# A change to a kernel

A Trainium2 kernel in raw Bass. Each change is traced through the code before it is run; then its result is given, and at the end why.

## The inputs

From the reference program:

~~~python
D_MODEL = 1024
BATCH = 1
SEQ = 256
DEPTH = 1
DEC_BATCH = 8
DEC_SEQ = 1
PAST_LEN = 2048
PAGE_SIZE = 128
GLA_HEADS = 4
GLA_KEY_WIDTH = D_MODEL // 2
GLA_VAL_WIDTH = D_MODEL
GLA_DK = GLA_KEY_WIDTH // GLA_HEADS
GLA_DV = GLA_VAL_WIDTH // GLA_HEADS
GLA_GATE_RANK = 16
GLA_GATE_TAU = 16.0
GLA_CHUNK = 64
RG_WIDTH = D_MODEL
RG_BLOCKS = 8
RG_BLOCK_W = RG_WIDTH // RG_BLOCKS
CONV_W = 4
RG_C = 8.0
N_BRANCH = 2
N_IN = 2 * GLA_KEY_WIDTH + 2 * GLA_VAL_WIDTH + GLA_GATE_RANK + RG_WIDTH + N_BRANCH * D_MODEL
N_EXPERTS = 32
TOP_K = 4
D_EXPERT = D_MODEL
SWIGLU_LIMIT = 7.0
SWIGLU_ALPHA = 1.702
MOE_BLOCK = 128
DEEPNORM_ALPHA = (2.0 * DEPTH) ** 0.25
DEEPNORM_BETA = (8.0 * DEPTH) ** -0.25
LN_EPS = 1e-5
kernel_name = 'gla_rglru_moe_deepnorm_step'
~~~

The reference program's inputs, by name, type and shape:

~~~text
x_prompt: float32 [1, 256, 1024]
x_sample: float32 [8, 1, 1024]
state_gla: float32 [1, 8, 4, 128, 256]
state_rglru: float32 [1, 8, 1024]
state_conv: float32 [1, 8, 3, 1024]
ln1_g: float32 [1, 1024]
ln1_b: float32 [1, 1024]
w_in: float32 [1, 1024, 6160]
gla_w_a2: float32 [1, 16, 512]
gla_b_a: float32 [1, 512]
gla_norm_g: float32 [1, 1024]
rg_conv_w: float32 [1, 4, 1024]
rg_conv_b: float32 [1, 1024]
rg_w_a: float32 [1, 8, 128, 128]
rg_b_a: float32 [1, 1024]
rg_w_x: float32 [1, 8, 128, 128]
rg_b_x: float32 [1, 1024]
rg_lambda: float32 [1, 1024]
b_merge: float32 [1, 2048]
w_branch: float32 [1, 2, 1024, 1024]
w_o: float32 [1, 1024, 1024]
ln2_g: float32 [1, 1024]
ln2_b: float32 [1, 1024]
router_w: float32 [1, 1024, 32]
router_b: float32 [1, 32]
moe_w_gu: float32 [1, 32, 1024, 2048]
moe_b_gu: float32 [1, 32, 2048]
moe_w_down: float32 [1, 32, 1024, 1024]
moe_b_down: float32 [1, 32, 1024]
~~~

## The kernel

This version passes the check below. Parts that the changes do not touch are left out, as marked.

~~~python
from contextlib import ExitStack
import concourse.bass as bass
from concourse import mybir
F32 = mybir.dt.float32
BF16 = mybir.dt.bfloat16
F32R = mybir.dt.float32r
I32 = mybir.dt.int32
ALU = mybir.AluOpType
ACT = mybir.ActivationFunctionType
AX_X = mybir.AxisListType.X
P = 128
D = 1024
NB = D // P
SEQ, DEC = 256, 8
T = SEQ + DEC
H, DK, DV = 4, 128, 256
# ... lines 17 to 22 left out
E = 32
SPLITS = 3
CAP = 64
PAIRS = E // 2
PASSES = -(-T // CAP)
F = D
ALPHA = 2.0 ** 0.25
EPS = 1e-5
LIMIT, SWISH = 7.0, 1.702
TILES = [(0, P), (P, P), (2 * P, DEC)]
NT = len(TILES)
# ... lines 34 to 46 left out
def mixer_jobs():
    jobs = ["low"] + [f"z{n}" for n in range(H)]
    jobs += [f"k{n}" for n in range(H)] + [f"q{n}" for n in range(H)]
    jobs += [f"xr{n}" for n in range(NB)] + ["v0", "v1"]
    for n in range(NB):
# ... lines 52 to 64 stand in the diff
    q0, k0, v0, g0 = 0, H * DK, 2 * H * DK, 2 * H * DK + D
    low0 = g0 + D
    xr0 = low0 + RANK
    m0 = xr0 + D
# ... lines 69 to 78 left out
    add_tiles("b1", w_branch[0, 1], 0, NB)
    add_tiles("b0", w_branch[0, 0], 0, NB)
    add_tiles("wo", w_o[0], 0, NB)
# ... lines 82 to 88 left out
    with ExitStack() as ctx:
        def sb(name, shape, dt=F32):
            return ctx.enter_context(nc.sbuf_tensor(name, shape, dt))
        def ps(name, shape):
            return ctx.enter_context(nc.psum_tensor(name, shape, F32))
        def sem(name):
            return ctx.enter_context(nc.semaphore(name))
# ... lines 96 to 109 left out
        arena = sb("arena", [P, 10 * SLOT])
        def slot(i, first=0, size=SLOT):
            return arena[:, i * SLOT + first:i * SLOT + first + size]
        def blocks(ap, n):
            return ap.rearrange("p (n t) -> p n t", n=n)
# ... lines 115 to 136 left out
        otok = slot(8, 0, NT * D).rearrange("p (t n) -> p t n", t=NT)
        mgla = blocks(slot(3), NB)
        mrg = blocks(slot(5), NB)
        oT = blocks(slot(4), NB)
        merged = blocks(slot(2), NB)
# ... lines 142 to 150 stand in the diff
        HF = F // 2
        x_flat = x_in[:, :, :].rearrange("p n t -> p (n t)")
        eo = x_flat[:, 0:D]
        wpick = x_flat[:, D:D + NT * 2 * CAP].rearrange("p (t c) -> p t c", t=NT)
        pick = x_flat[:, D + 384:D + 384 + NT * CAP].bitcast(BF16).rearrange("p (t c) -> p t c", t=NT)
# ... lines 156 to 159 left out
        xparts = [[slot(0, (3 * t + part) * HF, HF).bitcast(BF16) for part in range(3)] for t in range(2)]
# ... lines 161 to 166 left out
        def con(name):
            a, w = PACK[name]
            return consts[:, a:a + w]
        conv_w, conv_b = blocks(con("conv_w"), NB), con("conv_b")
        router_w = blocks(con("router_w"), NB)
        ident = sb("ident", [P, P])
        before = sb("before", [P, P])
        ones = sb("ones", [P, P])
# ... lines 175 to 180 left out
        rb = sb("rb", [P, E])
        Sg = sb("Sg", [P, H, DV])
        Se = slot(9, 256, H * DV).rearrange("p (h v) -> p h v", h=H)
        vdec = vtok[0:64, 2, 0:2 * DV]
        kdec = kdt[0:64, 2, 0:2 * DK]
# ... lines 186 to 192 stand in the diff
        sp_ = sb("sp_", [P, 5, NB])
        st = sb("st", [P, NT, H, 6])
        mv = sb("mv", [P, NT, H, 2])
        rs = sb("rs", [P, 2, NT * H])
        st1 = sb("st1", [P, NT, 2, 6])
        mv1 = sb("mv1", [P, NT, 2])
        rs1 = sb("rs1", [P, 2, NT])
        outs = sb("outs", [P, NOUT])
        lg = sb("lg", [P, NT, E])
# ... lines 202 to 204 left out
        cum2 = sb("cum2", [P, NT, E])
        sel = sb("sel", [P, NT, E])
# ... lines 207 to 213 stand in the diff
        NRX = (PASSES + 1) * E
        routes = slot(5, NT * D, 2 * NT * NRX)
        rankx = routes[:, 0:NT * NRX].rearrange("p (t e) -> p t e", t=NT)
        wtx = routes[:, NT * NRX:2 * NT * NRX].rearrange("p (t e) -> p t e", t=NT)
        keep3 = sb("keep3", [P, NT * E])
        which = sb("which", [3 * E, CAP])
# ... lines 220 to 223 left out
        ob = ps("ob", [P, 2, 512])
        GATE, UP, DOWN, ACTT = (pool4[:, i, :] for i in range(4))
        GATH, SCAT, SCAT2 = ub, ob, ub
        FIN = [[ub[:, 0, :], ub[:, 1, :]], [ob[:, 0, :], ob[:, 1, :]], [GATE[0:DEC, :], UP[0:DEC, :]]]
        tile_in = [sem(f"tile_in{i}") for i in range(4)]
        filled = [sem(f"filled{i}") for i in range(4)]
        drained = [sem(f"drained{i}") for i in range(4)]
        x_hi, x_lo, w_hi, w_lo = (sem(n) for n in ("x_hi", "x_lo", "w_hi", "w_lo"))
# ... lines 232 to 238 stand in the diff
        stored_early = sem("stored_early")
        pool_c = sem("pool_c")
        dve = sem("dve_step")
        act = sem("act_step")
        conv_done, rg_exp, rg_root, rg_rooted, rg_done = (sem(n) for n in ("conv_done", "rg_exp", "rg_root", "rg_rooted", "rg_done"))
        z_abs, z_min, z_ln, b_done, b_exp, gla_in = (sem(n) for n in ("z_abs", "z_min", "z_ln", "b_done", "b_exp", "gla_in"))
        gsig = sem("gsig")
        o_full, o_read, u_full, s_done, sg_read = (sem(n) for n in ("o_full", "o_read", "u_full", "s_done", "sg_read"))
# ... lines 247 to 253 stand in the diff
        dn_in = [sem(f"dn_in{k}") for k in range(NB)]
        gu_used, dn_used = sem("gu_used"), sem("dn_used")
# ... lines 256 to 262 stand in the diff
        picked, wpicked = sem("picked"), sem("wpicked")
        gath_done, xg_ready = sem("gath_done"), sem("xg_ready")
        gu_read, gclip, sig_done, act_ready = (sem(n) for n in ("gu_read", "gclip", "sig_done", "act_ready"))
        eo_ready, scat_done, scat_read = (sem(n) for n in ("eo_ready", "scat_done", "scat_read"))
        y2_var, y2_std, y2_done, tail = (sem(n) for n in ("y2_var", "y2_std", "y2_done", "tail_step"))
        def bank(name):
            return pool4[:, job[name] % 4, :]
        def open_job(eng, name):
            i = job[name]
            if i >= 4:
                eng.wait_ge(drained[i % 4], i // 4)
        def wait_filled(eng, name):
            eng.wait_ge(filled[job[name] % 4], job[name] // 4 + 1)
        def wait_drained(eng, name):
            eng.wait_ge(drained[job[name] % 4], job[name] // 4 + 1)
        fl = lambda name: filled[job[name] % 4]
        dr = lambda name: drained[job[name] % 4]
        def raw_block(p):
            i, half = tile_of[split_jobs[p]]
# ... lines 282 to 288 left out
            def done(self, ins):
                ins.then_inc(self.s, 1)
                self.n += 1
            def settle(self):
                self.eng.wait_ge(self.s, self.base + self.n)
# ... lines 294 to 306 left out
        def _(sp):
# ... lines 308 to 338 left out
            for i, t in enumerate((2, 0, 1)):
                first, rows = TILES[t]
# ... lines 341 to 345 left out
        def _(pool):
# ... lines 347 to 378 left out
            for b in range(4):
                pool.dma_start(dstate[b].rearrange("p (h v) -> p h v", h=H),
                               state_gla[0, b].rearrange("h p v -> p h v")).then_inc(dst_in[b], 16)
            pool.wait_ge(pool_c, 15)
            def state_load(b):
                i = b % 4
                pool.wait_ge(dst_out[i], 16)
                pool.dma_start(dstate[i].rearrange("p (h v) -> p h v", h=H),
                               state_gla[0, b].rearrange("h p v -> p h v")).then_inc(dst_in[i], 16)
            for b in range(4):
                pool.wait_ge(d_done, b + 1)
                pool.wait_ge(od_full, b + 1)
# ... lines 391 to 395 left out
            for b in range(4, DEC):
                pool.wait_ge(d_done, b + 1)
                pool.wait_ge(od_full, b + 1)
                pool.dma_start(gla_sample[0, b].rearrange("h p v -> p h v"),
                               dstate[b % 4].rearrange("p (h v) -> p h v", h=H)).then_inc(dst_out[b % 4], 16)
            pool.wait_ge(s_done, NCH * H)
# ... lines 402 to 411 stand in the diff
            wait_drained(pool, "wo7")
# ... lines 413 to 436 stand in the diff
        def _(pe):
            mm = nc.tensor.matmul
            def project(name, stage=0):
                p = split_of[name]
                pe.wait_ge(w_hi, p + 1)
                pe.wait_ge(w_lo, p + 1)
                open_job(pe, name)
                h, l = wh[p % SPLITS], wl[p % SPLITS]
                for k in range(NB):
                    if name in ("k0", "b10", "b00", "wo0"):
                        pe.wait_ge(x_lo, stage * NB + k + 1)
                    for w, x in ((h, xh[:, k, :]), (h, xl[k]), (l, xh[:, k, :])):
                        last = mm(bank(name)[:, 0:T], w[:, k, :], x, start=(k == 0 and w is h and x is not xl[k]),
                                  stop=(k == NB - 1 and w is l))
                last.then_inc(fl(name), 1)
            def turn(name, pieces):
                open_job(pe, name)
                for out, in_ in pieces:
                    rows = in_.shape[0]
                    last = nc.tensor.transpose(out, in_, ident[0:rows, 0:rows])
                last.then_inc(fl(name), 1)
# ... lines 458 to 525 left out
            def inter(c, state):
                cols = slice(c * CH, (c + 1) * CH)
                for h in range(2):
                    for head in (h, h + 2):
                        last = mm(place(head, c % 2 * CH), qe[:, head, cols], state[:, head, :], start=False, stop=True,
                                  skip_group_check=True)
# ... lines 532 to 553 left out
            inter(2, Sg).then_inc(sg_read, 1)
            project("m3")
            pe.wait_ge(s_done, 12)
            update(1, 1)
            project("m4")
            pe.wait_ge(s_done, 14)
# ... lines 560 to 565 stand in the diff
                pe.wait_ge(s_done, NCH * H)
                if b:
# ... lines 568 to 575 left out
                for h in range(H):
                    last = mm(ob[32 * h:32 * h + DEC, 0, 0:DV], qd[:, h, b, :],
                              dstate[b % 4][:, h * DV:(h + 1) * DV], start=(b == 0), stop=True,
                              skip_group_check=True)
                last.then_inc(od_full, 1)
# ... lines 581 to 584 left out
            for n in range(NB):
                name = f"ot{n}"
                h, c = n // 2, n % 2
                open_job(pe, name)
                for t, (first, rows) in enumerate(TILES[:2]):
                    nc.tensor.transpose(bank(name)[:, first:first + rows], otok[0:rows, t, n * P:(n + 1) * P], ident[:, :])
                own = slice(32 * h, 32 * h + DEC)
                nc.tensor.transpose(bank(name)[:, SEQ:T], odec[own, c * P:(c + 1) * P], ident[own, own]
# ... lines 593 to 628 stand in the diff
                for s in range(t + 1):
                    mm(bank("rk")[:, t * E:(t + 1) * E], (before16 if s == t else ones16)[:, :], sel16[:, s, :],
                       start=(s == 0), stop=(s == t))
# ... lines 632 to 638 stand in the diff
                            last = mm(GATH[:, n // 4, n % 4 * P:(n % 4 + 1) * P], xparts[t][part][:, n * P:(n + 1) * P],
                                      pick[:, t, :], start=(t == 0 and part == 0), stop=(t == NT - 1 and part == 2))
                last.then_inc(gath_done, 1)
            def turn_weights(done):
                for t, (first, rows) in enumerate(TILES):
# ... lines 644 to 653 stand in the diff
                    mm(out[:, c * P:(c + 1) * P], yacc[:, 4 * s + c, first:first + rows], ident[:, :],
                       start=(c == 0), stop=False)
            def body(it, pair, final=False):
                for j in range(2):
                    n = it * 2 + j
                    if j == 0:
                        pe.wait_ge(xg_ready, it + 1)
# ... lines 661 to 666 left out
                    for k in range(NB):
# ... lines 668 to 671 left out
                        last.then_inc(gu_used, 1)
# ... lines 673 to 714 left out
            for t in (2, 0, 1):
                first, rows = TILES[t]
# ... lines 717 to 720 left out
        def _(sc):
# ... lines 722 to 850 left out
            sc.wait_ge(od_full, DEC)
# ... lines 852 to 870 left out
                wait_drained(sc, f"b0{n}")
                high_operand(n, merged)
# ... lines 873 to 919 stand in the diff
                    n = it * 2 + j
                    sc.wait_ge(gclip, n + 1)
                    a(sbuf_, gbuf, ACT.Sigmoid, scale=SWISH).then_inc(sig_done, 1)
                    sc.wait_ge(act_tr, n + 1)
# ... lines 924 to 931 stand in the diff
                        nc.scalar.copy(eo[CAP:2 * CAP, 0:HF], DOWN[0:CAP, :]).then_inc(eo_last, 1)
                        return
                    for s in range(2):
                        last = nc.scalar.copy(eo[j * CAP:(j + 1) * CAP, s * HF:(s + 1) * HF],
                                              DOWN[s * CAP:(s + 1) * CAP, :])
                    last.then_inc(eo_ready, 1)
            body(moe_loops(sc, body), PAIRS - 1, final=True)
            for i, t in enumerate((2, 0, 1)):
                rows = TILES[t][1]
                sc.wait_ge(y2_var, i + 1)
                a(rs1[0:rows, 0, t:t + 1], rs1[0:rows, 0, t:t + 1], ACT.Sqrt).then_inc(y2_std, 1)
        @block.vector
        def _(v):
            me = Steps(v, dve)
            V = nc.vector
            stt, tt, ts = V.scalar_tensor_tensor, V.tensor_tensor, V.tensor_scalar
            def low_operand(k, src, stage):
                v.wait_ge(x_hi, stage * NB + k + 1)
                tt(xl[k], src[:, k, :], xh[:, k, :], ALU.subtract).then_inc(x_lo, 1)
            def late_part(p):
# ... lines 952 to 954 left out
                tt(wl[p % SPLITS][:, :, :], raw_block(p), wh[p % SPLITS][:, :, :], ALU.subtract).then_inc(w_lo, 1)
# ... lines 956 to 1079 left out
            V.tensor_copy(blocks(outs[:, OUT_HS:NOUT], NB), hs[:, :, SEQ:T]).then_inc(small_done, 1)
            v.wait_ge(small_done, 4)
            V.memset(lg[:, :, :], 0.0).then_inc(rg_done, 2)
            for t, (first, rows) in enumerate(TILES[:2]):
                name = f"kt{t}"
                wait_filled(v, name)
                V.tensor_copy(kdt[0:rows, t, :], bank(name)[0:rows, :]).then_inc(dr(name), 1)
# ... lines 1087 to 1090 left out
            for j in range(2):
                own = slice(32 * j, 32 * j + DEC)
                me.done(V.tensor_copy(dmask[own, :], ident[own, own]))
                last = V.tensor_copy(kdec[own, :], bank("kd")[own, 0:2 * DK])
            last.then_inc(dr("kd"), 1)
            wait_filled(v, "sc")
            tt(scs, bank("sc").rearrange("p (g t) -> p g t", t=CH),
# ... lines 1098 to 1103 stand in the diff
            k_row(1)
            me.settle()
            v.wait_ge(gla_in, 5)
            for t in range(2):
                for pair in range(2):
                    at = 8 * t + 4 * pair
                    v.wait_ge(u_full, 2 * t + pair + 1)
                    for h in (2 * pair, 2 * pair + 1):
                        u = ub[:, 0, (h % 2) * DV:(h % 2 + 1) * DV]
                        if t:
                            stt(Se[:, h, :], Sg[:, h, :], ebl[:, h, 2:3], u, ALU.mult, ALU.add).then_inc(s_done, 1)
# ... lines 1115 to 1119 left out
                    for h in (2 * pair, 2 * pair + 1):
                        u = ub[:, 1, (h % 2) * DV:(h % 2 + 1) * DV]
                        c = 2 * t + 1
                        stt(Sg[:, h, :], Se[:, h, :], ebl[:, h, c:c + 1], u, ALU.mult, ALU.add).then_inc(s_done, 1)
# ... lines 1124 to 1140 left out
            for b in range(DEC):
                v.wait_ge(dst_in[b % 4], 16 * (b // 4 + 1))
                v.wait_ge(d_full, b + 1)
                for h in range(H):
# ... lines 1145 to 1150 stand in the diff
                    tt(braw[r, :], braw[r, :], b3[r, :], ALU.subtract).then_inc(b_rest, 1)
                if b + 2 < DEC:
                    k_row(b + 2)
# ... lines 1154 to 1164 left out
            def norm_stats_decode():
# ... lines 1166 to 1169 left out
                ts(rs[:, 0, 2 * H:2 * H + 1], mv[:, 2, 0, 1:2], EPS, None, ALU.add).then_inc(o_var, 1)
# ... lines 1171 to 1175 left out
            for n in range(NB):
# ... lines 1177 to 1186 left out
                tt(merged[:, n, :], bank(f"b1{n}")[:, 0:T], mrg[:, n, :], ALU.mult).then_inc(dr(f"b1{n}"), 1)
# ... lines 1188 to 1190 left out
            for n in range(NB):
                wait_filled(v, f"ot{n}")
                tt(oT[:, n, :], bank(f"ot{n}")[:, 0:T], gT[:, n, :], ALU.mult).then_inc(dr(f"ot{n}"), 1)
# ... lines 1194 to 1197 left out
            for n in range(NB):
                wait_drained(v, f"m{n}")
                wait_drained(v, f"b1{n}")
            for n in range(NB):
# ... lines 1202 to 1204 left out
                tt(merged[:, n, :], merged[:, n, :], mgla[:, n, :], ALU.add).then_inc(dr(f"b0{n}"), 1)
# ... lines 1206 to 1208 left out
            v.wait_ge(x_again, 16)
            for n in range(NB):
# ... lines 1211 to 1231 stand in the diff
            ts(rs1[:, 0, :], mv1[:, :, 1], EPS, None, ALU.add).then_inc(y_var, 1)
# ... lines 1233 to 1261 stand in the diff
            me.settle()
            fourth = mx[:, :, 3:4].to_broadcast([P, NT, E])
            flat = lambda ap: ap[:, :, :].rearrange("p t e -> p (t e)")
            me.done(tt(eq[:, :, :], lg[:, :, :], fourth, ALU.is_equal))
            me.done(tt(cum2[:, :, :], lg[:, :, :], fourth, ALU.is_gt))
# ... lines 1267 to 1274 left out
            for s in (sel16, sel):
                tt(s[:, 0:2, :], cum2[:, 0:2, :], eq[:, 0:2, :], ALU.add).then_inc(sel_done, 1)
                tt(s[0:DEC, 2, :], cum2[0:DEC, 2, :], eq[0:DEC, 2, :], ALU.add).then_inc(sel_done, 1)
            v.wait_ge(sel_done, 4)
            tt(ex[:, :, :], lg[:, :, :], mx[:, :, 0:1].to_broadcast([P, NT, E]), ALU.subtract).then_inc(lg_done, 1)
            me.done(ts(eq[:, :, :], sel[:, :, :], -FAR, FAR, ALU.mult, ALU.add))
            me.settle()
            wait_filled(v, "rk")
            me.done(tt(rankx[:, :, 0:E], eq[:, :, :], bank("rk")[:, 0:NT * E].rearrange("p (t e) -> p t e", e=E), ALU.add))
            V.reduce_max(red[:, 0, 0:1], bank("rk")[:, NT * E:(NT + 1) * E], AX_X).then_inc(dr("rk"), 1)
            me.settle()
            iota4 = iota[:, :].unsqueeze(1).unsqueeze(1).to_broadcast([P, NT, 2, CAP])
            def choose(first):
# ... lines 1288 to 1293 stand in the diff
            v.wait_ge(pool_c, 15)
            def one_hot(first):
# ... lines 1296 to 1307 stand in the diff
            me.done(V.reciprocal(red[:, 3, :], red[:, 1, :]))
            me.settle()
# ... lines 1310 to 1318 stand in the diff
                for j in range(2):
                    n = it * 2 + j
                    e = pair * 2 + j
                    v.wait_ge(gu_used, n * NB + 2 * NB)
                    ts(gbuf, GATE, LIMIT, None, ALU.min).then_inc(gclip, 1)
                    ts(ubuf, UP, LIMIT, -LIMIT, ALU.min, ALU.max).then_inc(gu_read, 1)
# ... lines 1325 to 1334 left out
                    tt(act_s, tbuf, sbuf_, ALU.mult).then_inc(act_ready, 1)
                    if j == 0:
                        v.wait_ge(scat_read, it * 5 + 2)
                        for d in range(4):
                            v.wait_ge(scat_done, it * 5 + 2 + d)
                            y = yacc[:, 2 * d:2 * d + 2, :]
                            tt(y, y, (SCAT, SCAT2)[d % 2][:, :, 0:T], ALU.add).then_inc(scat_read, 1)
# ... lines 1342 to 1348 left out
                        else:
                            v.wait_ge(wpicked, it + 2)
                            v.wait_ge(gath_done, it + 1)
                            choose(bass.ds(it * 2 + 2, 2))
# ... lines 1353 to 1358 stand in the diff
            v.wait_ge(dn_used, n * NB + 2 * NB)
            V.tensor_copy(eo[CAP:2 * CAP, HF:2 * HF], DOWN[CAP:2 * CAP, :]).then_inc(eo_last, 1)
            me.s, me.n, me.base = tail, 0, 0
            v.wait_ge(ln2_in, 32)
            order = (2, 0, 1)
            def stats(i):
# ... lines 1365 to 1372 left out
                ts(rs1[0:rows, 0, t:t + 1], mv1[0:rows, t, 1:2], EPS, None, ALU.add).then_inc(y2_var, 1)
# ... lines 1374 to 1377 left out
            def finish(i):
# ... lines 1379 to 1381 left out
                me.done(V.reciprocal(rs1[0:rows, 1, t:t + 1], rs1[0:rows, 0, t:t + 1]))
                me.settle()
                y = y2[0:rows, t, :]
                stt(y, y, rs1[0:rows, 1, t:t + 1], ln2[0:rows, 1, :], ALU.mult, ALU.add).then_inc(y2_done, 1)
# ... lines 1386 to 1392 stand in the diff
def kernel(**inputs):
    import numpy as np
# ... lines 1395 to 1433 left out
~~~

## The check

Each version is built for the chip and then run in the instruction-level simulator with its race detector on. The run must end, and the outputs must be finite and agree with the reference within bounds. A version can fail by a data race, a semaphore race, a deadlock, NaN or inf, wrong values, a read of memory that it has not written, or a refusal by the build. The simulator fills memory that was never written with NaN and refuses most reads of bytes that still belong to an earlier tile.

## Change 1, to the kernel above

~~~diff
--- before.py
+++ after.py
@@ -52,13 +52,13 @@
         jobs += [f"r{n}", f"i{n}"]
     jobs += [f"v{n}" for n in range(2, NB)] + [f"g{n}" for n in range(NB)]
     jobs += [f"vt{t}{s}" for t in range(2) for s in range(2)] + ["vd"] + ["kt0", "kt1", "kd"] + ["sc"]
-    jobs += [f"m{n}" for n in range(2 * NB)] + [f"b1{n}" for n in range(NB)]
+    jobs += [f"m{n}" for n in range(NB)] + ["cd"] + [f"m{n}" for n in range(NB, 2 * NB)] + [f"b1{n}" for n in range(NB)]
     jobs += [f"ot{n}" for n in range(NB)] + [f"b0{n}" for n in range(NB)]
     jobs += [f"wo{n}" for n in range(6)] + [f"yt{t}0" for t in range(NT)]
     jobs += [f"wo{n}" for n in range(6, NB)] + [f"yt{t}1" for t in range(NT)]
-    jobs += [f"xt{n}" for n in range(4)] + [f"xt{n}" for n in range(4, NB)] + ["lg", "rk"]
+    jobs += ["lg"] + [f"xt{n}" for n in range(3)] + ["rk"] + [f"xt{n}" for n in range(3, NB)]
     return jobs
-def build(nc, xT, w_in, w_branch, w_o, gla_w_a2, rg_w_a, rg_w_x, state_gla, pack, b_gu, ln1_g, ln1_b, ln2_g, ln2_b,
+def build(nc, xT, w_in, w_branch, w_o, gla_w_a2, rg_w_a, rg_w_x, state_gla, pack, b_gu, ln2_g, ln2_b,
           router_b, w_gu, w_down, b_down, y_prompt, y_sample, gla_prompt, gla_sample, small):
     jobs = mixer_jobs()
     job = {n: i for i, n in enumerate(jobs)}
@@ -142,9 +142,9 @@
         x_res = blocks(slot(6), NB)
         yT = blocks(slot(0), NB)
         ytok = slot(8, 0, NT * D).rearrange("p (t n) -> p t n", t=NT)
-        x1 = slot(5, 0, NT * D).rearrange("p (t n) -> p t n", t=NT)
-        x1T = blocks(slot(4), NB)
-        ln1 = slot(7, 0, 2 * D).rearrange("p (a n) -> p a n", a=2)
+        lgs = slot(7, 0, T)
+        rw_b = slot(9, 1800, NB * E).rearrange("p (k e) -> p k e", k=NB)
+        pick0 = slot(2, D, NT * 2 * CAP).rearrange("p (t c) -> p t c", t=NT)
         ln2 = slot(3, 0, 2 * D).rearrange("p (a n) -> p a n", a=2)
         yacc = blocks(slot(4), NB)
         xg = blocks(slot(2, 0, NB * 2 * CAP), NB)
@@ -186,7 +186,6 @@
         odec = otok[:, 2, 0:DV]
         km = slot(9, 1280, 4 * DK)[0:64, :].rearrange("p (a n) -> p a n", a=2)
         dmask = sb("dmask", [64, DEC])
-        rest = [ytok[:, 0, :], ytok[:, 1, :], Sg[:, :, :].rearrange("p h v -> p (h v)")]
         ebl = sb("ebl", [P, H, NCH])
         ebd = sb("ebd", [P, H, DEC])
         qd = keep[:, 0:H * DEC * DEC].rearrange("p (h b c) -> p h b c", h=H, b=DEC)
@@ -207,7 +206,11 @@
         ex = sb("ex", [P, NT, E])
         red = sb("red", [P, 4, NT])
         flag = sb("flag", [P, 1], I32)
-        lgT = slot(6, 1100, T)[0:E, :]
+        stack = sb("stack", [P, E])
+        cdw = sb("cdw", [P, 2 * E])
+        cdv = sb("cdv", [P, 2 * E])
+        affine = sb("affine", [P, 2 * NB])
+        nmr = sb("nmr", [P, NT])
         before16 = sb("before16", [P, P], BF16)
         ones16 = sb("ones16", [P, P], BF16)
         sel16 = sb("sel16", [P, NT, E], BF16)
@@ -232,7 +235,7 @@
         b_rest = sem("b_rest")
         x_again = sem("x_again")
         x_landed, pack_in, low_in, a2_in, gate_in = (sem(n) for n in ("x_landed", "pack_in", "low_in", "a2_in", "gate_in"))
-        ln_in, ln2_in, rb_in, bdn_in = (sem(n) for n in ("ln_in", "ln2_in", "rb_in", "bdn_in"))
+        ln2_in, rb_in, bdn_in = (sem(n) for n in ("ln2_in", "rb_in", "bdn_in"))
         dst_in = [sem(f"dst_in{i}") for i in range(4)]
         dst_out = [sem(f"dst_out{i}") for i in range(4)]
         stored = sem("stored")
@@ -247,7 +250,9 @@
         km_done, d_full, d_done, od_full, od_sb = (sem(n) for n in ("km_done", "d_full", "d_done", "od_full", "od_sb"))
         od_clear = sem("od_clear")
         o_var, o_std, o_norm = (sem(n) for n in ("o_var", "o_std", "o_norm"))
-        y_var, y_std, y_norm, x1_done = (sem(n) for n in ("y_var", "y_std", "y_norm", "x1_done"))
+        y_stat, y_var, y_std, y_rs, y_norm = (sem(n) for n in ("y_stat", "y_var", "y_std", "y_rs", "y_norm"))
+        cdw_done, cd_read, pick0_done, gath0, xg0_dve = (
+            sem(n) for n in ("cdw_done", "cd_read", "pick0_done", "gath0", "xg0_dve"))
         lg_done, ex_done, sel_done, flag_done = (sem(n) for n in ("lg_done", "ex_done", "sel_done", "flag_done"))
         small_done = sem("small_done")
         gu_in = [sem(f"gu_in{k}") for k in range(NB)]
@@ -256,7 +261,7 @@
         braw_in, b3_step, oh_ready = sem("braw_in"), sem("b3_step"), sem("oh_ready")
         eo_last, xp_hi, xp_mid, xp_lo, xp_r1, xp_r2 = (
             sem(n) for n in ("eo_last", "xp_hi", "xp_mid", "xp_lo", "xp_r1", "xp_r2"))
-        eo_zero, x1_small, xp_zero, xp_r1_small = (sem(n) for n in ("eo_zero", "x1_small", "xp_zero", "xp_r1_small"))
+        eo_zero, xp_zero = sem("eo_zero"), sem("xp_zero")
         lgt_full, lgt_read = sem("lgt_full"), sem("lgt_read")
         swt_last, last_full, scat_last = (sem(n) for n in ("swt_last", "last_full", "scat_last"))
         act_tr, actt_ready = sem("act_tr"), sem("actt_ready")
@@ -402,10 +407,6 @@
             pool.dma_start(gla_prompt[0, 0].rearrange("h p v -> p h v"), Sg[:, :, :]).then_inc(stored_early, 16)
             pool.wait_ge(small_done, 4)
             pool.dma_start(small, outs[:, :]).then_inc(stored_early, 16)
-            wait_filled(pool, "b17")
-            wait_filled(pool, "b16")
-            pool.dma_start(ln1[:, 0, :], ln1_g.partition_broadcast(P).rearrange("p a e -> p (a e)")).then_inc(ln_in, 16)
-            pool.dma_start(ln1[:, 1, :], ln1_b.partition_broadcast(P).rearrange("p a e -> p (a e)")).then_inc(ln_in, 16)
             wait_drained(pool, "b07")
             pool.dma_start(ln2[:, 0, :], ln2_g.partition_broadcast(P).rearrange("p a e -> p (a e)")).then_inc(ln2_in, 16)
             pool.dma_start(ln2[:, 1, :], ln2_b.partition_broadcast(P).rearrange("p a e -> p (a e)")).then_inc(ln2_in, 16)
@@ -413,24 +414,7 @@
             g.memset(eo, 0.0).then_inc(eo_zero, 1)
             pool.wait_ge(eo_zero, 1)
             pool.dma_start(eo[0:E, :], b_down[0]).then_inc(bdn_in, 16)
-            pool.wait_ge(ln_in, 32)
-            pool.wait_ge(y_norm, 1)
-            y = x1[0:DEC, 2, :]
-            g.tensor_tensor(y, ytok[0:DEC, 2, :], ln1[0:DEC, 0, :], ALU.mult).then_inc(x1_small, 1)
-            pool.wait_ge(x1_small, 1)
-            g.tensor_tensor(y, y, ln1[0:DEC, 1, :], ALU.add).then_inc(x1_small, 1)
-            pool.wait_ge(x1_small, 2)
             pool.wait_ge(stored_early, 32)
-            for i, t in enumerate((2, 0, 1)):
-                rows = TILES[t][1]
-                y = rest[t][0:rows, :]
-                if t == 2:
-                    pool.wait_ge(xp_hi, 2)
-                    g.tensor_tensor(y, x1[0:rows, t, :], xparts[t][0][0:rows, :], ALU.subtract).then_inc(xp_r1_small, 1)
-                else:
-                    pool.wait_ge(xp_r2, i)
-                pool.wait_ge(xp_mid, i + 1)
-                g.tensor_tensor(y, y, xparts[t][1][0:rows, :], ALU.subtract).then_inc(xp_r2, 1)
             for i in range(4):
                 pool.wait_ge(dst_out[i], 32)
         @block.tensor
@@ -560,6 +544,9 @@
             inter(3, Se).then_inc(o_full, 1)
             for n in range(5, NB):
                 project(f"m{n}")
+            pe.wait_ge(cdw_done, 3)
+            open_job(pe, "cd")
+            mm(bank("cd")[:, 0:2 * E], ones[:, :], cdw[:, :], start=True, stop=True).then_inc(fl("cd"), 1)
             pe.wait_ge(o_read, 2)
             for b in range(DEC):
                 pe.wait_ge(km_done, b + 1)
@@ -593,36 +580,44 @@
                                     ).then_inc(fl(name), 1)
             for n in range(NB):
                 project(f"b0{n}", 2)
-            for s in range(2):
-                for n in (range(6), range(6, NB))[s]:
-                    project(f"wo{n}", 3)
-                if s == 1:
-                    wait_filled(pe, "wo7")
-                    pe.wait_ge(od_full, DEC)
-                    pe.sem_inc(gu_used, NB)
-                    pe.sem_inc(dn_used, NB)
-                for n in range(4 * s, 4 * s + 4):
-                    wait_drained(pe, f"wo{n}")
+            def logits(half):
+                for k in range(4 * half, 4 * half + 4):
+                    wait_drained(pe, f"wo{k}")
+                for j in range(4):
+                    k = 4 * half + j
+                    last = mm(ob[32 * j:32 * j + E, 0, 0:T], router_w[:, k, :], yT[:, k, :], start=(half == 0),
+                              stop=(half == 1), skip_group_check=True)
+                return last
+            def turn_y(s):
                 for t, (first, rows) in enumerate(TILES):
                     name = f"yt{t}{s}"
                     turn(name, [(bank(name)[0:rows, c * P:(c + 1) * P], yT[:, 4 * s + c, first:first + rows])
                                 for c in range(4)])
+            def turn_x(blocks_):
+                for n in blocks_:
+                    name = f"xt{n}"
+                    turn(name, [(bank(name)[:, first:first + rows], ytok[0:rows, t, n * P:(n + 1) * P])
+                                for t, (first, rows) in enumerate(TILES)])
+            for n in range(6):
+                project(f"wo{n}", 3)
+            logits(0)
+            turn_y(0)
+            for n in range(6, NB):
+                project(f"wo{n}", 3)
+            wait_filled(pe, "wo7")
+            pe.wait_ge(od_full, DEC)
+            pe.sem_inc(gu_used, NB)
+            pe.sem_inc(dn_used, NB)
+            logits(1).then_inc(lgt_full, 1)
+            turn_y(1)
+            pe.wait_ge(lgt_read, 1)
+            open_job(pe, "lg")
+            for t, (first, rows) in enumerate(TILES):
+                last = mm(bank("lg")[0:rows, t * E:(t + 1) * E], lgs[:, first:first + rows], stack[:, :],
+                          start=True, stop=True)
+            last.then_inc(fl("lg"), 1)
             pe.wait_ge(y_norm, NT)
-            def logits(k):
-                wait_drained(pe, f"xt{k}")
-                return mm(ob[0:E, 0, 0:T], router_w[:, k, :], x1T[:, k, :], start=(k == 0), stop=(k == NB - 1))
-            for n in range(NB):
-                name = f"xt{n}"
-                turn(name, [(bank(name)[:, first:first + rows], ytok[0:rows, t, n * P:(n + 1) * P])
-                            for t, (first, rows) in enumerate(TILES)])
-                if n >= 3:
-                    logits(n - 3)
-            for k in range(NB - 3, NB):
-                last = logits(k)
-            last.then_inc(lgt_full, 1)
-            pe.wait_ge(lgt_read, 1)
-            turn("lg", [(bank("lg")[0:rows, t * E:(t + 1) * E], lgT[:, first:first + rows])
-                        for t, (first, rows) in enumerate(TILES)])
+            turn_x(range(3))
             pe.wait_ge(sel_done, 2)
             open_job(pe, "rk")
             for t in range(NT):
@@ -632,7 +627,19 @@
             for s in range(NT):
                 last = mm(bank("rk")[:, NT * E:(NT + 1) * E], ones16[:, :], sel16[:, s, :], start=(s == 0), stop=(s == NT - 1))
             last.then_inc(fl("rk"), 1)
+            turn_x(range(3, NB))
+            pe.wait_ge(pick0_done, 1)
+            for half in range(2):
+                for t, (first, rows) in ((2, TILES[2]), (0, TILES[0]), (1, TILES[1])):
+                    for c in range(4):
+                        n = 4 * half + c
+                        last = mm(GATH[:, half, c * P:(c + 1) * P], ytok[0:rows, t, n * P:(n + 1) * P], pick0[0:rows, t, :],
+                                  start=(t == 2 and c == 0), stop=(t == 1), skip_group_check=True)
+                last.then_inc(gath0, 1)
+            pe.wait_ge(gath0, 2)
+            pe.sem_inc(gath_done, 1)
             def gather():
+                pe.wait_ge(xp_lo, NT)
                 for n in range(NB):
                     for t in range(NT):
                         for part in range(3):
@@ -644,10 +651,9 @@
                     last = nc.tensor.transpose(SCAT[:, 0, first:first + rows], wpick[0:rows, t, :],
                                                ident[0:rows, 0:rows])
                 last.then_inc(done, 1)
-            pe.wait_ge(xp_lo, NT)
-            pe.wait_ge(picked, 1)
-            gather()
-            wait_drained(pe, "rk")
+            for n in range(4, NB):
+                wait_drained(pe, f"xt{n}")
+            pe.wait_ge(xg0_dve, 1)
             pe.wait_ge(bdn_in, 16)
             def final_rows(out, s, first, rows):
                 for c in range(4):
@@ -873,47 +879,43 @@
             for n in range(NB - 3):
                 after(f"wo{n}")
             for s in range(2):
+                if s == 1:
+                    sc.wait_ge(lgt_full, 1)
+                    nc.scalar.copy(lgs, ob[:, 0, 0:T]).then_inc(lgt_read, 1)
                 for t, (first, rows) in enumerate(TILES):
                     name = f"yt{t}{s}"
-                    wait_filled(sc, name)
+                    sc.wait_ge(y_stat, NT * s + t + 1)
                     nc.scalar.copy(ytok[0:rows, t, s * 512:(s + 1) * 512], bank(name)[0:rows, :]).then_inc(dr(name), 1)
             sc.wait_ge(y_var, 1)
             a(rs1[:, 0, :], rs1[:, 0, :], ACT.Sqrt).then_inc(y_std, 1)
-            def x1_hi(t):
+            sc.wait_ge(y_rs, 1)
+            for n in range(NB):
+                wait_drained(sc, f"yt{n % NT}1")
+            for t, (first, rows) in enumerate(TILES):
+                a(ytok[0:rows, t, :], ytok[0:rows, t, :], ACT.Identity, bias=nmr[0:rows, t:t + 1],
+                  scale=rs1[0:rows, 1, t:t + 1]).then_inc(y_norm, 1)
+            for n in range(NB):
+                wait_filled(sc, f"xt{n}")
+                a(yacc[:, n, :], bank(f"xt{n}")[:, 0:T], ACT.Identity, bias=affine[:, NB + n:NB + n + 1],
+                  scale=affine[:, n:n + 1]).then_inc(dr(f"xt{n}"), 1)
+            def take(n, view):
+                return a(xg[:, n, :], view, ACT.Identity, bias=con("ln1_b")[:, n:n + 1], scale=con("ln1_g")[:, n:n + 1])
+            sc.wait_ge(gath0, 1)
+            for n in range(4):
+                last = take(n, GATH[:, 0, n * P:(n + 1) * P])
+            last.then_inc(xg_ready, 1)
+            for t in (0, 1, 2):
                 rows = TILES[t][1]
                 if t == 2:
-                    sc.wait_ge(x1_small, 2)
                     sc.wait_ge(xp_zero, 3)
-                else:
-                    sc.wait_ge(x1_done, t + 1)
-                nc.scalar.copy(xparts[t][0][0:rows, :], x1[0:rows, t, :]).then_inc(xp_hi, 1)
-            def x1_mid(t):
-                rows = TILES[t][1]
-                if t == 2:
-                    sc.wait_ge(xp_r1_small, 1)
-                else:
-                    sc.wait_ge(xp_r1, t + 1)
-                nc.scalar.copy(xparts[t][1][0:rows, :], rest[t][0:rows, :]).then_inc(xp_mid, 1)
-            for n in range(NB):
-                wait_filled(sc, f"xt{n}")
-                a(x1T[:, n, :], bank(f"xt{n}")[:, 0:T], ACT.Identity, bias=con("ln1_b")[:, n:n + 1],
-                  scale=con("ln1_g")[:, n:n + 1]).then_inc(dr(f"xt{n}"), 1)
-                if n in (4, 5, 6):
-                    x1_hi({4: 0, 5: 2, 6: 1}[n])
-            x1_mid(2)
-            x1_mid(0)
-            sc.wait_ge(lgt_full, 1)
-            nc.scalar.copy(lgT, ob[0:E, 0, 0:T]).then_inc(lgt_read, 1)
-            x1_mid(1)
-            for i, t in enumerate((2, 0, 1)):
-                rows = TILES[t][1]
-                sc.wait_ge(xp_r2, i + 1)
-                nc.scalar.copy(xparts[t][2][0:rows, :], rest[t][0:rows, :]).then_inc(xp_lo, 1)
+                nc.scalar.copy(xparts[t][0][0:rows, :], ytok[0:rows, t, :]).then_inc(xp_hi, 1)
             sc.wait_ge(lg_done, 1)
             a(ex[:, :, :], ex[:, :, :], ACT.Exp).then_inc(ex_done, 1)
-            sc.wait_ge(gath_done, 1)
-            nc.scalar.copy(xg, GATH[:, :, :].rearrange("p a n -> p (a n)").rearrange("p (n c) -> p n c", n=NB)
-                           ).then_inc(xg_ready, 1)
+            for part, ready, made in ((1, xp_r1, xp_mid), (2, xp_r2, xp_lo)):
+                for t in (0, 1, 2):
+                    rows = TILES[t][1]
+                    sc.wait_ge(ready, t + 1)
+                    nc.scalar.copy(xparts[t][part][0:rows, :], ytok[0:rows, t, :]).then_inc(made, 1)
             nc.scalar.copy(rs[0:1, 0, 0:1], ident[0:1, 0:1]).then_inc(eo_ready, 1)
             def body(it, pair, final=False):
                 for j in range(2):
@@ -924,8 +926,9 @@
                     nc.scalar.copy(act_t, ACTT.rearrange("p (c s) -> p c s", c=4)).then_inc(actt_ready, 1)
                     if j == 1 and not final:
                         sc.wait_ge(gath_done, it + 2)
-                        nc.scalar.copy(xg, GATH[:, :, :].rearrange("p a n -> p (a n)").rearrange("p (n c) -> p n c", n=NB)
-                                       ).then_inc(xg_ready, 1)
+                        for b in range(NB):
+                            last = take(b, GATH[:, b // 4, b % 4 * P:(b % 4 + 1) * P])
+                        last.then_inc(xg_ready, 1)
                     sc.wait_ge(dn_used, n * NB + 2 * NB)
                     sc.wait_ge(scat_done, it * 5 + 5)
                     if final and j == 1:
@@ -1098,6 +1101,15 @@
                causal[:, :].unsqueeze(1).to_broadcast([P, 8, CH]), ALU.mult).then_inc(dr("sc"), 1)
             wait_drained(v, "kd")
             me.settle()
+            me.done(tt(rw_b, router_w, con("ln1_b").unsqueeze(2).to_broadcast([P, NB, E]), ALU.mult))
+            V.reduce_sum(stack[:, :], ident[:, :].rearrange("p (g e) -> p e g", g=4), AX_X).then_inc(cdw_done, 1)
+            me.settle()
+            V.reduce_sum(cdw[:, E:2 * E], rw_b.rearrange("p k e -> p e k"), AX_X).then_inc(cdw_done, 1)
+            me.done(tt(router_w, router_w, con("ln1_g").unsqueeze(2).to_broadcast([P, NB, E]), ALU.mult))
+            me.done(ts(affine[:, 0:NB], con("ln1_g"), ALPHA, None, ALU.mult))
+            me.done(ts(affine[:, NB:2 * NB], con("ln1_b"), ALPHA, None, ALU.mult))
+            me.settle()
+            V.reduce_sum(cdw[:, 0:E], router_w.rearrange("p k e -> p e k"), AX_X).then_inc(cdw_done, 1)
             def k_row(b):
                 ts(km[:, b % 2, :], kdec, dmask[:, b:b + 1], None, ALU.mult).then_inc(km_done, 1)
             k_row(0)
@@ -1145,6 +1157,11 @@
                     sl = dstate[b % 4][:, h * DV:(h + 1) * DV]
                     last = stt(sl, sl, ebd[:, h, b:b + 1], ub[:, h % 2, h // 2 * DV:(h // 2 + 1) * DV], ALU.mult, ALU.add)
                 last.then_inc(d_done, 1)
+                if b == 0:
+                    wait_filled(v, "cd")
+                    v.wait_ge(rb_in, 16)
+                    me.done(V.tensor_copy(cdv[:, 0:E], bank("cd")[:, 0:E]))
+                    tt(cdv[:, E:2 * E], bank("cd")[:, E:2 * E], rb[:, :], ALU.add).then_inc(dr("cd"), 1)
                 if b in (1, 2):
                     v.wait_ge(b3_step, b)
                     r = slice(0, (3 - b) * E)
@@ -1211,21 +1228,24 @@
                 wait_filled(v, f"wo{n}")
                 stt(yT[:, n, :], x_res[:, n, :], ALPHA, bank(f"wo{n}")[:, 0:T], ALU.mult, ALU.add).then_inc(dr(f"wo{n}"), 1)
                 late_part(split_of[f"wo{n}"] + SPLITS)
-                if n in (1, 3):
-                    V.memset(xparts[2][n // 2], 0.0).then_inc(xp_zero, 1)
-            me.done(V.memset(mv1[:, :, :], 1.0))
-            me.done(V.tensor_copy(before16[:, :], before[:, :]))
-            me.done(V.tensor_copy(ones16[:, :], ones[:, :]))
-            for t in (sel, sel16, ex):
-                me.done(V.memset(t[:, :, :], 0.0))
-            me.done(V.memset(keep3[:, :], 1.0))
-            me.settle()
-            me.done(V.memset(keep3[:, 0:NT * E:E], 0.0))
-            for s in range(2):
-                for t, (first, rows) in enumerate(TILES):
-                    wait_drained(v, f"yt{t}{s}")
-                    me.done(V.bn_stats(st1[0:rows, t, s, :], ytok[0:rows, t, s * 512:(s + 1) * 512]))
-            me.settle()
+                if n == 0:
+                    me.done(V.memset(mv1[:, :, :], 1.0))
+                    me.done(V.tensor_copy(before16[:, :], before[:, :]))
+                    me.done(V.tensor_copy(ones16[:, :], ones[:, :]))
+                if n == 2:
+                    for t in (sel, sel16, ex):
+                        me.done(V.memset(t[:, :, :], 0.0))
+                    me.done(V.memset(keep3[:, :], 1.0))
+                    me.settle()
+                    me.done(V.memset(keep3[:, 0:NT * E:E], 0.0))
+                if n in (1, 3, 4):
+                    V.memset(xparts[2][(1, 3, 4).index(n)], 0.0).then_inc(xp_zero, 1)
+                if n in (5, NB - 1):
+                    s = n // 7
+                    for t, (first, rows) in enumerate(TILES):
+                        wait_filled(v, f"yt{t}{s}")
+                        V.bn_stats(st1[0:rows, t, s, :], bank(f"yt{t}{s}")[0:rows, :]).then_inc(y_stat, 1)
+            v.wait_ge(y_stat, 2 * NT)
             for t, (first, rows) in enumerate(TILES):
                 me.done(V.bn_aggr(mv1[0:rows, t, :], st1[0:rows, t, :, :].rearrange("p a b -> p (a b)")))
             me.settle()
@@ -1233,29 +1253,19 @@
             v.wait_ge(y_std, 1)
             me.done(V.reciprocal(rs1[:, 1, :], rs1[:, 0, :]))
             me.settle()
-            for t in (2, 0, 1):
-                rows = TILES[t][1]
-                ts(ytok[0:rows, t, :], ytok[0:rows, t, :], mv1[0:rows, t, 0:1], rs1[0:rows, 1, t:t + 1],
-                   ALU.subtract, ALU.mult).then_inc(y_norm, 1)
-            v.wait_ge(ln_in, 32)
-            v.wait_ge(y_norm, NT)
-            for t in range(2):
-                me.done(tt(x1[:, t, :], ytok[:, t, :], ln1[:, 0, :], ALU.mult))
-            me.settle()
-            for t in range(2):
-                tt(x1[:, t, :], x1[:, t, :], ln1[:, 1, :], ALU.add).then_inc(x1_done, 1)
-            V.memset(xparts[2][2], 0.0).then_inc(xp_zero, 1)
-            for n in range(NB):
-                wait_filled(v, f"xt{n}")
-            for t, (first, rows) in enumerate(TILES[:2]):
-                v.wait_ge(xp_hi, 2 * t + 1)
-                tt(ytok[0:rows, t, :], x1[0:rows, t, :], xparts[t][0][0:rows, :], ALU.subtract).then_inc(xp_r1, 1)
-            v.wait_ge(rb_in, 16)
+            stt(nmr[:, :], mv1[:, :, 0], -1.0, rs1[:, 1, :], ALU.mult, ALU.mult).then_inc(y_rs, 1)
             wait_filled(v, "lg")
-            me.done(tt(lg[:, 0:2, :], bank("lg")[:, 0:2 * E].rearrange("p (t e) -> p t e", e=E),
-                       rb[:, :].unsqueeze(1).to_broadcast([P, 2, E]), ALU.add))
-            tt(lg[0:DEC, 2, :], bank("lg")[0:DEC, 2 * E:3 * E], rb[0:DEC, :], ALU.add).then_inc(dr("lg"), 1)
+            for t, (first, rows) in enumerate(TILES):
+                last = stt(lg[0:rows, t, :], bank("lg")[0:rows, t * E:(t + 1) * E], rs1[0:rows, 1, t:t + 1],
+                           cdv[0:rows, E:2 * E], ALU.mult, ALU.add)
+                if t < 2:
+                    me.done(last)
+            last.then_inc(dr("lg"), 1)
+            v.wait_ge(y_rs, 1)
             wait_drained(v, "lg")
+            me.settle()
+            for t, (first, rows) in enumerate(TILES):
+                me.done(stt(lg[0:rows, t, :], cdv[0:rows, 0:E], nmr[0:rows, t:t + 1], lg[0:rows, t, :], ALU.mult, ALU.add))
             me.settle()
             for t in range(NT):
                 me.done(V.max(mx[:, t, :], lg[:, t, :]))
@@ -1288,6 +1298,8 @@
                 tt(pick.rearrange("p t (j c) -> p t j c", j=2), iota4,
                    rankx[:, :, first].unsqueeze(3).to_broadcast([P, NT, 2, CAP]), ALU.is_equal).then_inc(picked, 1)
             wait_drained(v, "rk")
+            tt(pick0.rearrange("p t (j c) -> p t j c", j=2), iota4,
+               rankx[:, :, 0:2].unsqueeze(3).to_broadcast([P, NT, 2, CAP]), ALU.is_equal).then_inc(pick0_done, 1)
             choose(slice(0, 2))
             V.memset(rs[0:1, 1, 0:1], 0.0).then_inc(gu_read, 1)
             V.memset(rs[0:1, 1, 1:2], 0.0).then_inc(scat_read, 1)
@@ -1296,12 +1308,26 @@
                 ts(oh[:, :], which[:, :], eid[:, first], None, ALU.is_equal).then_inc(oh_ready, 1)
             v.wait_ge(b3_step, 3)
             one_hot(slice(0, 1))
+            for p in range(1, PASSES + 1):
+                me.done(ts(rankx[:, :, p * E:(p + 1) * E], rankx[:, :, 0:E], -float(CAP * p), None, ALU.add))
+            me.done(V.memset(wpick[:, :, :], 0.0))
+            v.wait_ge(gath0, 2)
+            for n in range(4, NB):
+                last = ts(xg[:, n, :], GATH[:, 1, n % 4 * P:(n % 4 + 1) * P], con("ln1_g")[:, n:n + 1], con("ln1_b")[:, n:n + 1],
+                          ALU.mult, ALU.add)
+                if n < NB - 1:
+                    me.done(last)
+            last.then_inc(xg0_dve, 1)
+            def part_left(part, made, left):
+                for t in (0, 1, 2):
+                    rows = TILES[t][1]
+                    v.wait_ge(made, t + 1)
+                    tt(ytok[0:rows, t, :], ytok[0:rows, t, :], xparts[t][part][0:rows, :], ALU.subtract).then_inc(left, 1)
+            part_left(0, xp_hi, xp_r1)
             v.wait_ge(ex_done, 1)
             me.done(tt(ex[:, :, :], ex[:, :, :], sel[:, :, :], ALU.mult))
             me.settle()
             me.done(V.reduce_sum(red[:, 1, :], ex[:, :, :], AX_X))
-            me.done(V.memset(wpick[:, :, :], 0.0))
-            me.done(ts(yacc, x1T, ALPHA, None, ALU.mult))
             me.settle()
             me.done(ts(red[:, 1, :], red[:, 1, :], 1e-30, None, ALU.max))
             me.settle()
@@ -1310,9 +1336,7 @@
             me.done(tt(wtx[:, :, 0:E], ex[:, :, :], red[:, 3, :].unsqueeze(2).to_broadcast([P, NT, E]), ALU.mult))
             me.settle()
             V.tensor_copy(wpick[:, :, 0:E], wtx[:, :, 0:E]).then_inc(wpicked, 1)
-            for p in range(1, PASSES + 1):
-                me.done(ts(rankx[:, :, p * E:(p + 1) * E], rankx[:, :, 0:E], -float(CAP * p), None, ALU.add))
-            me.settle()
+            part_left(1, xp_mid, xp_r2)
             ts(flag[:, :], red[:, 0, 0:1], float(CAP), None, ALU.is_gt).then_inc(flag_done, 1)
             def body(it, pair, final=False):
                 me.n, me.base = 0, it * STEP + base
@@ -1353,6 +1377,7 @@
                 assert me.n == STEP, me.n
             STEP = 2
             base = me.n
+            v.wait_ge(xp_lo, NT)
             at = moe_loops(v, body)
             body(at, PAIRS - 1, final=True)
             n = at * 2 + 1
@@ -1386,7 +1411,7 @@
             for i in range(NT):
                 stats(i)
                 finish(i)
-_NAMES = ("xT", "w_in", "w_branch", "w_o", "gla_w_a2", "rg_w_a", "rg_w_x", "state_gla", "pack", "moe_b_gu", "ln1_g", "ln1_b",
+_NAMES = ("xT", "w_in", "w_branch", "w_o", "gla_w_a2", "rg_w_a", "rg_w_x", "state_gla", "pack", "moe_b_gu",
           "ln2_g", "ln2_b", "router_b", "moe_w_gu", "moe_w_down", "moe_b_down")
 _OUTS = (("y_prompt", (1, SEQ, D)), ("y_sample", (DEC, 1, D)), ("gla_prompt", (1, 1, H, DK, DV)),
          ("gla_sample", (1, DEC, H, DK, DV)), ("small", (P, NOUT)))
~~~

### Trace

1. Hunks in order.
   - `mixer_jobs`: adds "cd" between m7 and m8; the tail becomes lg, xt0-2, rk, xt3-7.
   - `build` loses ln1_g/ln1_b. x1, x1T, ln1, rest and lgT go; `lgs` (slot 7), `rw_b` (slot 9 from 1800) and `pick0` (slot 2 from 1024) arrive.
   - New sb tensors: stack, cdw, cdv, affine, nmr. Semaphores are swapped to match.
   - Pool: the ln1 loads and the residual arithmetic go.
   - PE: the cd matmul, logits on raw yT into four quadrants of `ob`, an fp32 first gather, and the xp_lo wait moved into `gather`.
   - ACT: lgs copy, in-place normalisation, yacc straight from xt, affine in `take`, new split order.
   - DVE: folded router weights, cdv, bn_stats from PSUM, nmr, new logit formula, pick0, xg blocks 4-7, `part_left`.

2. Algebra. x1 = (y·r + nmr)·g + b with nmr = -mean·r. Logits are then r·(y·gW) + nmr·sum(gW) + (sum(bW) + rb). `cdw[:, 0:E]` holds per-partition sums of gW and `cdw[:, E:2*E]` those of bW. The ones matmul sums them over partitions. `cdv` adds rb to the second half, and the two `stt` groups form exactly this expression. Closed.

3. Can rw_b read an already scaled router_w? `rw_b` is counted with me.done and `me.settle()` precedes the in-place product with ln1_g. A second settle precedes the last reduce_sum. PE waits `cdw_done, 3` long before logits, so it sees scaled weights. rw_b ends at 1800+256 = 2056. With blocks of 8·264, SLOT would be 2112, and km ends at 1280+512 = 1792. Se ends at 1280. Earlier tenants of that range are in lines left out.

4. Does cd deadlock? DVE at b==0 first needs d_full 1, then filled cd. PE issues cd before the decode loop, so cd is not behind any d_full. `open_job(pe, "cd")` needs the job four back, m4, drained. The m jobs are drained on lines not printed; m5, m6 and m7 already needed m1 to m3. The first user of cd's bank afterwards is m11, and DVE drains cd at b==0. `v.wait_ge(rb_in, 16)` is met earlier than before; the rb load is left out, and rb is a tensor of its own. Nothing printed makes a cycle.

5. Banks of the tail. Let wo0 be job a. yt00, yt10, yt20 are a+6 to a+8, wo6/wo7 a+9/a+10, yt01 to yt21 a+11 to a+13, lg a+14, xt0-2 a+15 to a+17, rk a+18, xt3-7 a+19 to a+23.
   - yt20 needs wo4 drained; DVE does that at n=4, before it waits on yt at n=5.
   - wo6 needs wo5, drained at n=5 before the stats. wo7 needs yt00, which ACT drains after y_stat 1.
   - yt21 needs wo6 and lg needs wo7. xt0 needs yt01, rk needs lg, xt3 needs xt0, drained by ACT.
   PE waits lgt_read only after turn_y(1). ACT copies lgs on lgt_full, which PE gives before turn_y(1). No cycle. Waiting xt4 to xt7 drained clears all four banks before GATE/UP/DOWN/ACTT use.

6. Logits in `ob`. Outputs sit at partitions 0, 32, 64, 96, each 32 rows and 264 columns. half 0 starts and half 1 accumulates. The Trainium skill says a first_mm clears one bank × the quadrants written, so the four groups do not disturb each other even though they stay open across turn_y(0) and wo6/wo7, which use other banks. All 128 partitions are written before `copy(lgs, ob[:, 0, 0:T])`. `stack[p,e]` is 1 where p mod 32 = e, so lgs^T·stack adds the four partial sums. The decode sums formerly in ob reach otok's odec before the ot transposes, so they are read by then.

7. Statistics and ytok. DVE bn_stats reads each yt bank and increments y_stat; ACT copies only after that count, so the two never meet in a bank. mv1's memset is settled at n==2, before bn_aggr. nmr is signalled by y_rs, and ACT waits it. ACT also waits its own yt01, yt11, yt21 drains; yt10 and yt20 share those banks with lower counts, and yt00 precedes wo7, hence lgt_full. So the in-place activation follows all six copies. PE waits y_norm NT before xt.

8. First gather. For each bank the order is t=2, 0, 1 with start only at t=2, c=0. That clears the bank's bits on all four quadrants (M=128). Columns c=1..3 then overwrite and later tiles add: the skill's idiom of first_mm only on the first matmul in a bank with disjoint columns. Both operands are fp32, and `pick0[0:rows, t, :]` uses only valid rows. ACT reads bank 0 after gath0 1 while PE writes bank 1; DVE reads bank 1 after gath0 2. Are blocks 4-7 ready for PE? xg0_dve comes with n=7, last on the strict-FIFO VectorE queue, and PE waits it; blocks 0-3 come with xg_ready. Empty slots now hold ln1_b instead of 0, but their scatter weight is zero.

9. Residual split. ACT copies part 0 on all t (xp_hi); DVE waits gath0 2 and each xp_hi, then subtracts in ytok. PE's xt and fp32 reads of ytok precede gath0 2. ACT's Exp waits lg_done, given before choose; DVE's ex_done wait comes after part_left(0), which needs only xp_hi. ACT meets xp_r1 after Exp, DVE meets xp_mid after ex_done, then xp_r2 and xp_lo. No circle. `gather` waits xp_lo NT before reading the parts; flag_done follows part_left(1).

10. gath_done: one increment by `pe.sem_inc`, after `pe.wait_ge(gath0, 2)`, on PE, like the later ones. DVE waits it+1 before the next choose. `take` waits it+2 and rereads ub as the old copy did. STEP stays 2, since the changed me.done calls precede base.

11. Overlaps. merged is finished before wo, so pick0 at slot 2 1024 to 1408 is clear of it and of xg (0 to 1024). xparts[2] is placed in lines left out; its third memset moves to n==4 and pick0 must not meet it. That cannot be settled. routes start at slot 5 + 3072 and end at 4224, within slot 6; x_res there is last read at wo7, earlier on DVE. yacc in slot 4 replaces x1T there.

12. SBUF growth is about 128+256+256+64+12 bytes a partition; small.

13. No printed line gives a fault. The riskiest new access is the in-place rewriting of ytok, closed by `v.wait_ge(gath0, 2)` and the xp_hi/xp_mid waits. What remains is placement in unseen lines (xparts[2], the older tenant of slot 9, the rb load). The forecast is a pass.

Verdict before the run: it passes the check (chance of passing: 75 in 100).

### Result

The version passed the check. It also gave the right result on a Trainium2 chip.

## Why change 1 passed

A near version failed with a data race:

~~~text
RaceCondition: Single-core race (core 0)
WRITE(arena) without proper synchronization with prior op READ(arena) which is Activation instruction #261, but this WRITE is only synchronized with Activation instructions through #260.
Prior Instruction I-5071 : ACT TensorCopy wait:S[xp_r2]>=1 out=[dt.bfloat16@arena_set+2048:[[42240, 128], [1, 1024]]] in=[dt.float32@arena_set+16896:[[21120, 128], [1, 1024]]]  update:S[xp_lo]++1
[cut]
~~~

From that version to this one:

~~~diff
--- before.py
+++ after.py
@@ -1378,4 +1378,5 @@
             STEP = 2
             base = me.n
+            v.wait_ge(xp_lo, NT)
             at = moe_loops(v, body)
             body(at, PAIRS - 1, final=True)
~~~

The place most easily broken is the hand-over of slot 8 from the residual split to the expert loop. ACT's last copies, `xparts[t][part]` from `ytok` with `made` = xp_lo, still read `ytok` when DVE finishes `part_left(1, xp_mid, xp_r2)`. The change moves PE's `pe.wait_ge(xp_lo, NT)` into `gather()`. It also makes ACT signal the first `xg_ready` before the split, so neither `xg_ready` nor `gu_used` now covers these copies before DVE's first loop writes. `v.wait_ge(xp_lo, NT)` before `moe_loops(v, body)` restores the order.

The near version lacks only that line. Its message names the ACT copy waiting `S[xp_r2]>=1` and updating xp_lo. Its input starts at fp32 16896 = 8·2112, the start of `ytok` tile 0; its output, bf16 2048, is fp32 1024, part 2 of tile 0. The writer is cut; it is likely a DVE write in the loop, whose buffer addresses are left out. "Through #260" fits: DVE's last printed wait on ACT before the loop is xp_mid 3, given by the copy issued just before this one.

The rule, from the message, is that a write must be ordered after an earlier read of the same bytes on another engine. The near version on a chip: not run.

The trace in hindsight. The trace is incomplete where it matters: step 1 does not list `v.wait_ge(xp_lo, NT)`. Step 9 follows xp_lo only to `gather`, and step 13 closes the `ytok` rewriting with gath0, xp_hi and xp_mid, which cover the split's own writes but not the final ACT reads against later loop writes. The pass was therefore forecast without the line that the near version shows to be needed. Steps 3, 4 and 11 left open the older tenant of slot 9, the rb load and the place of `xparts[2]`, all in left-out lines; the pass in the simulator and the right result on the chip show no failure from them in those runs.

To carry over. When a change moves a wait later on one engine, or signals readiness earlier, list every engine whose writes were ordered only through it, and check that each still waits for the last read before reusing those bytes.
